# A change to a kernel

A Trainium2 kernel in raw Bass. Each change is traced through the code before it is run; then its result is given, and at the end why.

## The inputs

From the reference program:

~~~python
D_MODEL = 1024
BATCH = 1
SEQ = 1024
DEPTH = 2
DEC_BATCH = 8
DEC_SEQ = 8
PAST_LEN = 1024
PAGE_SIZE = 128
N_EVEN = (DEPTH + 1) // 2
N_ODD = DEPTH // 2
H_A = 8
DH_A = 64
FOX_W = H_A * DH_A
Q_BLOCK = 128
H_B = 8
DH_B = 64
RW_W = H_B * DH_B
R_W = 64
R_A = 64
R_V = 32
R_G = 128
RW_GN_EPS = 64e-5
H_C = 8
DK_C = 128
DV_C = 128
GDN_K = H_C * DK_C
GDN_V = H_C * DV_C
GDN_QKV = 2 * GDN_K + GDN_V
CONV_C = 4
GDN_CHUNK = 64
D_FF = 2816
CONV_F = 3
EPS = 1e-6
FOX_COLS = 4 * FOX_W + H_A
RW_COLS = 3 * RW_W + R_W + R_A + R_G
EV_IN = FOX_COLS + RW_COLS
EV_MIX = FOX_W + RW_W
OD_IN = GDN_QKV + GDN_V + 2 * H_C
kernel_name = 'fox_rwkv7_gdn_convffn_hybrid_step'
F32 = jnp.float32
~~~

The reference program's inputs, by name, type and shape:

~~~text
x_prompt: float32 [1, 1024, 1024]
x_sample: float32 [8, 8, 1024]
cache_fox_k: float32 [1, 80, 128, 8, 64]
cache_fox_v: float32 [1, 80, 128, 8, 64]
cache_fox_logf: float32 [1, 80, 128, 8]
state_rwkv: float32 [1, 8, 8, 64, 64]
state_rwkv_shift: float32 [1, 8, 1792]
state_gdn: float32 [1, 8, 8, 128, 128]
state_gdn_conv: float32 [1, 8, 3, 3072]
state_ffn_conv: float32 [2, 8, 2, 5632]
page_table: int32 [8, 8]
norm_mix: float32 [2, 1024]
norm_ffn: float32 [2, 1024]
norm_out: float32 [1024]
ev_w_in: float32 [1, 1024, 3848]
ev_w_out: float32 [1, 1024, 1024]
fox_b_f: float32 [1, 8]
fox_q_gain: float32 [1, 64]
fox_k_gain: float32 [1, 64]
rw_mu: float32 [1, 1792]
rw_w0: float32 [1, 512]
rw_w2: float32 [1, 64, 512]
rw_a0: float32 [1, 512]
rw_a2: float32 [1, 64, 512]
rw_g2: float32 [1, 128, 512]
rw_k_k: float32 [1, 512]
rw_k_a: float32 [1, 512]
rw_r_k: float32 [1, 8, 64]
rw_ln_w: float32 [1, 512]
rw_ln_b: float32 [1, 512]
rw_v0: float32 [0, 512]
rw_v1: float32 [0, 512, 32]
rw_v2: float32 [0, 32, 512]
od_w_in: float32 [1, 1024, 4112]
od_w_out: float32 [1, 1024, 1024]
gdn_conv_w: float32 [1, 4, 3072]
gdn_A_log: float32 [1, 8]
gdn_dt_bias: float32 [1, 8]
gdn_norm_w: float32 [1, 128]
ffn_w_up: float32 [2, 1024, 5632]
ffn_conv_w: float32 [2, 3, 5632]
ffn_conv_b: float32 [2, 5632]
ffn_w_down: float32 [2, 2816, 1024]
~~~

## The kernel

This version passes the check below. Parts that the changes do not touch are left out, as marked.

~~~python
from contextlib import ExitStack
import concourse.bass as bass
from concourse import mybir
F32 = mybir.dt.float32
F32R = mybir.dt.float32r
I32 = mybir.dt.int32
ACT = mybir.ActivationFunctionType
ALU = mybir.AluOpType
AX = mybir.AxisListType
P = 128
D = 1024
KD = D // P
# ... lines 13 to 19 left out
H, DH = 8, 64
FOX_W = H * DH
FOX_COLS = 4 * FOX_W + H
RW_W = H * DH
R_W, R_A, R_G = 64, 64, 128
RW_COLS = 3 * RW_W + R_W + R_A + R_G
# ... lines 26 to 29 left out
DK = 128
# ... lines 31 to 36 left out
RW_GN_EPS = 64e-5
# ... lines 38 to 62 left out
class Chain:
    def __init__(self, eng, sem, per=0):
        self.eng, self.sem, self.per, self.n, self.base = eng, sem, per, 0, 0
    def turn(self, i):
        self.base, self.n = i * self.per, 0
    def __call__(self, ins):
        self.n += 1
        ins.then_inc(self.sem, 1)
        self.eng.wait_ge(self.sem, self.base + self.n)
    def close(self):
        assert self.n == self.per, (self.n, self.per)
def bc(ap, axis, n):
    shape = list(ap.shape)
    new = ap.unsqueeze(axis)
    shape.insert(axis, n)
    return new.to_broadcast(shape)
# ... lines 79 to 194 left out
def norm(nc, C, name, xT, gain, xh, xl, conv=None):
# ... lines 196 to 204 left out
        (g_in, filled, squared_a, squared_d, summed, meaned, rooted, diagonal, spreads, normed, high, low) = (
            ph.sem(n) for n in ("g_in", "filled", "squared_a", "squared_d", "summed", "meaned", "rooted",
                                "diagonal", "spreads", "normed", "high", "low"))
# ... lines 208 to 276 left out
def project_rows(nc, name, xh, xl, w, cw, n, dst):
    with Phase(nc, name) as ph:
# ... lines 279 to 286 left out
        high, low, summed, evicted, pace = (ph.sem(s) for s in ("high", "low", "summed", "evicted", "pace"))
# ... lines 288 to 362 left out
def project_back(nc, name, srcs, mh, ml, w, xT):
    with Phase(nc, name) as ph:
# ... lines 365 to 370 left out
        high, low, summed, added, pace = (ph.sem(n) for n in ("high", "low", "summed", "added", "pace"))
# ... lines 372 to 433 left out
def turn_conv(nc, C, ph, state, conv_w, conv_b, T1, prev, cw_sb):
# ... lines 435 to 437 left out
    per = 512 // rows
# ... lines 439 to 450 left out
    def tensor(pe):
        pe.wait_ge(got, 16 * (3 if conv_b is not None else 2))
        for f in range(n_tiles):
            at = f // per * 512 + f % per * rows
# ... lines 455 to 457 left out
    def scalar(act):
        act.wait_ge(turned, 1)
        for f0 in range(0, n_tiles, per):
            m = min(per, n_tiles - f0)
            at = f0 // per * 512
# ... lines 463 to 492 left out
def conv_up(nc, C, name, xh, xl, w, taps, cw_sb, prev, tail, dst=None, wd=None, xT=None):
# ... lines 494 to 497 left out
    R = len(slots)
# ... lines 499 to 501 left out
    with Phase(nc, name) as ph:
# ... lines 503 to 507 left out
        cur = ph.sb("cur", [P, 2, nw])
# ... lines 509 to 609 left out
        def _(act):
# ... lines 611 to 614 left out
            def body(i, first):
                for r, (s, half) in enumerate(slots):
# ... lines 617 to 633 left out
                    act.activation(conv[:, b, 0:SEQ], hp[:, b, 0:SEQ], ACT.Identity, bias=bias,
                                   scale=cur[:, b, 0:1])
# ... lines 636 to 700 left out
def fox_prep(nc, C, p, q_gain, k_gain, b_f, qkA, sog, qTs, kTs, lfs, fk, fv, flf):
    A = DH + 2
    N = NT + 1
    with Phase(nc, "fxp") as ph:
# ... lines 705 to 707 left out
        sq = ph.sb("sq", [P, 2, 2 * H * DH])
# ... lines 709 to 857 left out
def fox_prompt(nc, C, qkA, sog, fv, mixT):
    A = DH + 2
    U = 2 * NT
    with Phase(nc, "fx") as ph:
# ... lines 862 to 870 left out
        S = [ph.ps(f"S{b}", [P, 2, 512]) for b in range(2)]
# ... lines 872 to 874 left out
        (v_in, masked, staged, scored, maxed, expd, turned, copied, valued, rinv, gated, o_turned, mixed) = (
            ph.sem(s) for s in ("v_in", "masked", "staged", "scored", "maxed", "expd", "turned", "copied",
                                "valued", "rinv", "gated", "o_turned", "mixed"))
# ... lines 878 to 941 left out
        def _(act):
            act.sem_inc(expd, 2)
            act.sem_inc(mixed, 1)
            def exp(i, u):
                L = (u % NT + 1) * P
                act.wait_ge(maxed, i * U + (u + 1))
                act.activation(pr[:, u % 2, :L], S[u % 2].rearrange("p a b -> p (a b)")[:, :L], ACT.Exp,
                               bias=mx[:, u:u + 1], accum_out=rs[:, u:u + 1]).then_inc(expd, 1)
# ... lines 950 to 966 left out
        def _(dve):
# ... lines 968 to 991 left out
            def finish(i, u):
                hb, qt = divmod(u, NT)
                b = u
                dve.wait_ge(expd, i * U + (u + 3))
# ... lines 996 to 1005 left out
def fox_sample(nc, C, qTs, kTs, lfs, sog, fv, pool_k, pool_v, pool_lf, page_table, mixT):
    HQ = H * TS
    NK = PAST + TS
    with Phase(nc, "fs") as ph:
# ... lines 1010 to 1036 left out
        S = ph.ps("S", [P, 1024])
# ... lines 1038 to 1043 left out
        (table_in, consts, staged, k_turned, k_copied, scored, l_turned, scanned, shifted, expd, p_turned,
         p_copied, valued, masked, o_turned, reduced, gate_turned) = (ph.sem(s) for s in (
             "table_in", "consts", "staged", "k_turned", "k_copied", "scored", "l_turned", "scanned", "shifted",
             "expd", "p_turned", "p_copied", "valued", "masked", "o_turned", "reduced", "gate_turned"))
        dve_step, pace = ph.sem("dve_step"), ph.sem("pace")
# ... lines 1049 to 1082 left out
        def _(pe):
# ... lines 1084 to 1090 left out
            def body(i, b, j):
# ... lines 1092 to 1099 left out
                pe.wait_ge(shifted, i + 1)
# ... lines 1101 to 1116 left out
                pe.wait_ge(expd, i + 1)
# ... lines 1118 to 1128 left out
                pe.wait_ge(masked, i + 1)
# ... lines 1130 to 1136 left out
        def _(act):
            act.wait_ge(gate_turned, 1)
            act.copy(sgT[:], psK[0][:, :, :NS]).then_inc(k_copied, 2)
            def body(i, b, j):
# ... lines 1141 to 1144 left out
                act.wait_ge(shifted, i + 2)
                act.activation(pr[:], st[:], ACT.Exp, bias=mx[:], accum_out=rs[:]).then_inc(expd, 1)
# ... lines 1147 to 1152 left out
        def _(dve):
            dve.sem_inc(scanned, 1)
            dve.sem_inc(shifted, 1)
# ... lines 1156 to 1168 left out
            dve.tensor_scalar(causal[:], causal[:], 1.0, -NEG, ALU.subtract, ALU.mult).then_inc(consts, 1)
            dve.wait_ge(consts, 7)
            def body(i, b, j):
# ... lines 1172 to 1189 left out
                dve.tensor_reduce(mx[:], st[:], AX.X, ALU.max, negate=True).then_inc(shifted, 1)
                dve.wait_ge(expd, i + 1)
                step(dve.reciprocal(ri[:], rs[:]))
                dve.wait_ge(valued, i + 3)
                dve.scalar_tensor_tensor(om[:], O[:HQ, :], ri[:], headmask.rearrange("p h d -> p (h d)"),
                                         ALU.mult, ALU.mult).then_inc(masked, 1)
# ... lines 1196 to 1201 left out
            dve.wait_ge(dve_step, NB * step.per)
            dve.tensor_tensor(mixT[:, 0:4, SEQ:], red[:], sgT[:], ALU.mult)
GROUP = 4
def inverse_buffers(ph, T):
    return {n: [ph.sb(f"{n}{g}", [T, GROUP, T]) for g in range(2)] for n in ("NL", "X", "XT", "PX")}
# ... lines 1207 to 1213 left out
def inverse_pool(pool, C, I, s, NT_, T, levels, i, pace):
    for l in range(levels):
        for g in range(2):
            n = 2 * l + g
            if l:
                pool.wait_ge(s["p_done"], i * (2 * levels) + (n - 1))
            if l == 1:
# ... lines 1221 to 1227 stand in the diff
        return mm
    def half_heads(ps, lhsT, rhs, l, second):
        for h in range(GROUP):
            mm = pe.matmul(half_columns(ps[:T, h * P:h * P + T], l, second, T), lhsT[:, h, :],
                           half_columns(rhs[:, h, :], l, second, T), start=True, stop=True)
        return mm
    for l in range(levels):
        for g in range(2):
            n = 2 * l + g
            bank = 3 * g
            pe.wait_ge(s["n_level"], i * (2 * levels) + (n + 1))
            if l:
                pe.wait_ge(s["x_added"], i * (2 * levels) + (n - 1))
            ident = C["ident"][:T, :T]
            heads(PS[:, bank], I["NL"][g], lambda h: ident if l == 0 else I["X"][g][:, h, :])\
                .then_inc(s["p_done"], 1)
        for g in range(2):
            if l == 0:
                continue
            n = 2 * l + g
            bank = 3 * g
            pe.wait_ge(s["p_copied"], i * (2 * (levels - 1)) + (n - 1))
# ... lines 1250 to 1255 stand in the diff
            n = 2 * l + g
# ... lines 1257 to 1263 stand in the diff
    for l in range(levels):
        for g in range(2):
            n = 2 * l + g
            X, XT = I["X"][g], I["XT"][g]
            if l == 0:
                dve.wait_ge(s["p_done"], i * (2 * levels) + (n + 1))
                dve.tensor_tensor(X[:], bank(3 * g), ident, ALU.add)
                dve.tensor_tensor(XT[:], I["NL"][g][:], ident, ALU.add).then_inc(s["x_added"], 1)
            else:
                dve.wait_ge(s["x_done"], i * (2 * (levels - 1)) + (n - 1))
                if l < levels - 1:
                    x = half_columns(X[:], l, 0, T)
# ... lines 1276 to 1281 stand in the diff
        s = ph.sem("made")
        block = ph.block()
        @block.gpsimd
        def _(pool):
            step = Chain(pool, s)
# ... lines 1287 to 1293 left out
            for l in range(7):
                step(pool.tensor_tensor(C["join"][:, l, :], blocks[:, l + 1, :], blocks[:, l, :], ALU.subtract))
def rwkv_weights(ph):
    R = {n: ph.sb(n, [P, RW_W]) for n in ("k_k", "k_a", "r_k", "ln_w", "ln_b", "g2")}
    R["mu"] = ph.sb("mu", [P, RW_COLS])
    R["wa0"] = ph.sb("wa0", [P, 2, RW_W])
    R["wa2"] = ph.sb("wa2", [P, 2, RW_W])
    return R
def rwkv(nc, C, sample, R, prw, state_in, shift_in, W, mixT, state_out, shift_out):
    T = NS if sample else P
    NSEQ = NB if sample else 1
    levels = 3 if sample else 7
# ... lines 1306 to 1308 left out
    with Phase(nc, "rs" if sample else "rw") as ph:
        cur = ph.sb("cur", [T, RW_COLS])
        pm = ph.sb("prv", [T, 2 * NB * P if sample else RW_COLS])
        prv, mu = pm[:, :RW_COLS], R["mu"][:T]
        raw = cur if sample else ph.sb("raw", [T, RW_COLS])
        rk = prv[:, 0:RW_W] if sample else ph.sb("rk", [T, RW_W])
        par = {n: R[n][:T] for n in ("k_k", "k_a", "r_k", "ln_w", "ln_b")}
        wa0, wa2, g2 = R["wa0"][:T], R["wa2"], R["g2"]
# ... lines 1317 to 1319 left out
        lowT = ph.sb("lowT", [P, 2, T])
        za = ph.sb("za", [T, 2, RW_W])
        g = ph.sb("g", [T, RW_W])
        gp = ph.sb("gp", [T, RW_W])
        e0, e1, e2 = (ph.sb(n, [T, RW_W]) for n in ("e0", "e1", "e2"))
        kk, sq, kf, bb = (ph.sb(n, [T, RW_W]) for n in ("kk", "sq", "kf", "bb"))
        at, rt = e0, e1
        bt, kt = (ph.sb(n, [T, RW_W]) for n in ("bt", "kt"))
        s8, m8, r8, bon = (ph.sb(n, [T, H]) for n in ("s8", "m8", "r8", "bon"))
# ... lines 1329 to 1332 left out
        u0, u = (ph.sb(n, [T, RW_W]) for n in ("u0", "u"))
        S = ph.sb("S", [P, NSEQ, PR, P])
        S0 = None if sample else ph.sb("S0", [P, PR, P])
        pre = ph.sb("pre", [P, NSEQ, PR, P])
        y = ph.sb("y", [T, RW_W])
        if sample:
            sT = ph.sb("sT", [P, PR, 2, T])
            ux = pm.rearrange("p (n b c) -> p n b c", n=2, b=NB)
        I = inverse_buffers(ph, T)
        PS = ph.ps("PS", [P, 8, 512])
# ... lines 1343 to 1349 stand in the diff
        block = ph.block()
        ident = C["ident"]
        def tiles(eng, body):
# ... lines 1353 to 1359 left out
        def heads(ap):
            return ap.rearrange("p (h d) -> p h d", h=H)
        @block.sync
        def _(sp):
            def load(i):
                sp.dma_start(raw[:], prw[bass.ds(i * P + (tok0 + 1), T), :]).then_inc(s["rows_in"], 16)
                sp.dma_start(prv[:], prw[bass.ds(i * P + tok0, T), :]).then_inc(s["rows_in"], 16)
            load(0)
            if not sample:
                sp.dma_start(mu[:], W["mu"].partition_broadcast(T)).then_inc(s["par_in"], 16)
                for n in ("k_k", "k_a", "r_k"):
                    sp.dma_start(par[n][:], W[n].partition_broadcast(T)).then_inc(s["par_in"], 16)
            sp.wait_ge(s["setup"], 1 if sample else 2)
            if not sample:
                sp.dma_start(wa2[0:R_W, 0, :], W["w2"]).then_inc(s["par_in"], 16)
                sp.dma_start(wa2[R_W:, 1, :], W["a2"]).then_inc(s["par_in"], 16)
# ... lines 1376 to 1382 left out
            if sample:
                sp.wait_ge(s["rows_in"], 32)
                sp.dma_start(prv[0:T:TS, :], shift_in).then_inc(s["rows_in"], 16)
            else:
                with sp.Fori(0, NT - 1) as i:
                    sp.wait_ge(s["shifted"], i + 1)
# ... lines 1389 to 1398 left out
        def _(pool):
# ... lines 1400 to 1405 left out
            if not sample:
                made(pool.memset(wa2[:], 0.0))
# ... lines 1408 to 1414 left out
            made(pool.tensor_tensor(mask[:, 0, :], tri[:T, :T], ident[:T, :T], ALU.subtract))
# ... lines 1416 to 1418 left out
            else:
                made(pool.tensor_copy(cols[:, 0:1], C["tri"][:, 63:64]))
                made(pool.tensor_tensor(cols[:, 1:2], C["ones"][:, 0:1], cols[:, 0:1], ALU.subtract))
                made(pool.memset(cols[:, 2:8], 0.0))
# ... lines 1423 to 1429 stand in the diff
                pool.wait_ge(s["differed"], i + 1)
                pool.tensor_tensor(prv[:], prv[:], mu[:], ALU.mult).then_inc(s["mixed_in"], 1)
            def body(i, last):
                step.turn(i)
                pool.wait_ge(s["squared"], i + 1)
                pool.tensor_tensor(r8[:], m8[:], C["half"][:T, :H], ALU.pow).then_inc(s["kk_rooted"], 1)
                pool.wait_ge(s["tilded"], i + 1)
                step(pool.tensor_tensor(rk[:], cur[:, 0:RW_W], kf[:], ALU.mult))
                pool.tensor_tensor(rk[:], rk[:], par["r_k"][:], ALU.mult).then_inc(s["rk_done"], 1)
                if not last:
# ... lines 1440 to 1445 stand in the diff
            mix(0)
            if not sample:
# ... lines 1448 to 1451 left out
        def _(act):
            act.sem_inc(s["tile_done"], 1)
            if not sample:
                act.dma_start(wa0[:, 0, :], W["w0"].partition_broadcast(T)).then_inc(s["par_in"], 16)
                act.dma_start(wa0[:, 1, :], W["a0"].partition_broadcast(T)).then_inc(s["par_in"], 16)
                act.dma_start(g2[:], W["g2"]).then_inc(s["par_in"], 16)
                for n in ("ln_w", "ln_b"):
                    act.dma_start(par[n][:], W[n].partition_broadcast(T)).then_inc(s["par_in"], 16)
            if sample:
                for b in range(NB):
# ... lines 1462 to 1481 stand in the diff
                for n in range(2):
                    ins = act.copy(arT[:, :, n, :], pairs(PS[:, 4 + n, :])[:, :, :T])
                ins.then_inc(s["ar_copied"], 1)
                if sample:
                    act.wait_ge(s["s_turned"], 1)
                    act.copy(sT[:], PS[:, 3, :].rearrange("p (m a t) -> p m a t", m=PR, a=2)).then_inc(s["s0_done"], 1)
                act.wait_ge(s["u0_sum"], i + 1)
                act.copy(u0[:], PS[:T, 6, :]).then_inc(s["u0_done"], 1)
# ... lines 1490 to 1495 stand in the diff
            for b in range(NSEQ):
                act.wait_ge(s["st_turned"], (NB if sample else 0) + b + 1)
                act.copy(pre[:, b], pairs(PS[:, b % 2, :])).then_inc(s["st_copied"], 1)
        @block.tensor
        def _(pe):
# ... lines 1501 to 1511 left out
            def body(i):
                pe.wait_ge(s["gate_in"], i + 1)
                pe.sem_inc(pace, 1)
                for n in range(2):
                    mm = pe.transpose(PS[:, 6, n * T:(n + 1) * T], cur[:, 3 * RW_W + n * P:3 * RW_W + (n + 1) * P],
                                      ident[:T, :T])
# ... lines 1518 to 1524 stand in the diff
                for m in range(PR):
                    mm = pe.matmul(PS[:, 7, m * 8:(m + 1) * 8], gp[:, m * P:(m + 1) * P], cols[:], start=True,
# ... lines 1527 to 1532 stand in the diff
                        mm = pe.transpose(PS[:, 4 + n, m * P:m * P + T], t[:, m * P:(m + 1) * P], ident[:T, :T])
                mm.then_inc(s["turned"], 1)
                pe.wait_ge(s["ar_copied"], i + 1)
                pe.wait_ge(s["bk_copied"], i + 1)
                if sample:
# ... lines 1538 to 1542 left out
                    mm.then_inc(s["s_turned"], 1)
                    pe.wait_ge(s["s0_done"], 1)
# ... lines 1545 to 1553 left out
                pe.wait_ge(s["masked"], i * 4 + 4)
                pe.wait_ge(s["s0_done"], i + 1)
                def with_state(bank, n):
                    for m in range(PR):
                        c = slice(m * P, (m + 1) * P)
                        if sample:
                            pe.matmul(PS[:T, bank, c], sT[:, m, n, :], ident[:], start=True, stop=False)
                        else:
                            pe.matmul(PS[:T, bank, c], arT[:, m, n, :], S0[:, m, :], start=True, stop=False)
                        for h in (2 * m, 2 * m + 1):
                            hc = slice(h * DH, (h + 1) * DH)
                            if n:
                                pe.matmul(PS[:T, bank, hc], LB[:, h, 1, :], u[:, hc], start=False, stop=False)
                            mm = pe.matmul(PS[:T, bank, hc], LK[:, h, n, :],
# ... lines 1568 to 1575 stand in the diff
                    hc = slice(h * DH, (h + 1) * DH)
                    mm = pe.matmul(PS[:T, 7, hc], I["XT"][h // GROUP][:, h % GROUP, :], u0[:, hc], start=True,
                                   stop=True)
                mm.then_inc(s["u_sum"], 1)
                pe.wait_ge(s["u_done"], i + 1)
                if sample:
                    with_state(6, 1).then_inc(s["ys_sum"], 1)
                    for m in range(PR):
                        pe.wait_ge(s["spread"], m + 1)
                        for half in range(2):
                            for n, t in enumerate((bt, kt)):
# ... lines 1587 to 1589 left out
                        mm.then_inc(s["ys_sum"], 1)
                else:
                    with_state(6, 1)
                    for m in range(PR):
                        c = slice(m * P, (m + 1) * P)
                        pe.matmul(PS[:, 0, c], bt[:, c], u[:, c], start=True, stop=False)
                        mm = pe.matmul(PS[:, 0, c], kt[:, c], cur[:, 2 * RW_W + m * P:2 * RW_W + (m + 1) * P],
                                       start=False, stop=True)
                    mm.then_inc(s["ys_sum"], 1)
                pe.wait_ge(s["y_done"], i + 1)
# ... lines 1600 to 1602 left out
                mm.then_inc(s["y_turned"], 1)
            tiles(pe, body)
            pe.wait_ge(s["state_done"], 2 * NB if sample else NT)
            for b in range(NSEQ):
                if b >= 2:
                    pe.wait_ge(s["st_copied"], b - 1)
                for m in range(PR):
                    mm = pe.transpose(PS[:, b % 2, m * P:(m + 1) * P], S[:, b, m, :], ident[:])
# ... lines 1611 to 1617 stand in the diff
            k_, r_, v_ = cur[:, RW_W:2 * RW_W], cur[:, 0:RW_W], cur[:, 2 * RW_W:3 * RW_W]
            def body(i):
# ... lines 1620 to 1626 stand in the diff
                step(dve.tensor_reduce(s8[:], heads(sq[:]), AX.X, ALU.add))
                dve.tensor_scalar(m8[:], s8[:], 1e-6, None, ALU.add).then_inc(s["squared"], 1)
                dve.wait_ge(s["tanhd"], i + 1)
                gd = cur[:, 3 * RW_W + R_W + R_A:]
# ... lines 1631 to 1654 stand in the diff
                dve.wait_ge(s["rk_done"], i + 1)
                step(dve.tensor_reduce(bon[:], heads(rk[:]), AX.X, ALU.add))
                for n in range(4):
# ... lines 1658 to 1662 left out
                    keep = bc(bc(mask.rearrange("p a t -> p (a t)"), 1, 2), 1, 2)
                    dve.copy_predicated(dst, keep.bitcast(I32), src[:, :, :, :2 * T]).then_inc(s["masked"], 1)
                inverse_dve(dve, C, I, inv, PS, T, levels, i)
# ... lines 1666 to 1682 stand in the diff
                        ins = dve.tensor_tensor(S[rows, 0, :, rows], pairs(PS[:, 0, :])[rows, :, rows],
                                                S0[rows, :, rows], ALU.add)
# ... lines 1685 to 1691 stand in the diff
                        if m:
                            dve.wait_ge(s["ys_sum"], m + 1)
                        c = slice(m * P, (m + 1) * P)
                        dve.tensor_tensor(ux[:, 0], bc(u[:, c], 1, NB), seg, ALU.mult)
                        dve.tensor_tensor(ux[:, 1], bc(v_[:, c], 1, NB), seg, ALU.mult).then_inc(s["spread"], 1)
                        dve.wait_ge(s["ys_sum"], m + 2)
                        for q in range(2):
                            rows = slice(q * DH, (q + 1) * DH)
                            src = PS[:, 0:2, :].rearrange("p a (b c) -> p (a b) c", c=P)
                            ins = dve.tensor_tensor(S[rows, :, m, rows], src[rows, :, rows], S[rows, :, m, rows],
                                                    ALU.add)
                        step(ins)
# ... lines 1704 to 1710 stand in the diff
    with Phase(nc, "gg") as ph:
        ba = ph.sb("ba", [P, NT + 1, 2 * H])
        ab = ph.sb("ab", [P, 2, H])
        x, e, l, eb = (ph.sb(n, [P, NT + 1, H]) for n in ("x", "e", "l", "eb"))
        rows_in, loaded, exps, ready, negged = (ph.sem(n) for n in ("rows_in", "loaded", "exps", "ready", "negged"))
        step_sem, zeroed = ph.sem("step"), ph.sem("zeroed")
        block = ph.block()
        cols = slice(GDN_W, GDN_W + 2 * H)
# ... lines 1719 to 1729 left out
        def _(act):
            act.wait_ge(rows_in, 64)
            act.activation(ab[:, 0, :], ab[:, 0, :], ACT.Exp)
            act.activation(eb[:], ba[:, :, 0:H], ACT.Exp, scale=-1.0).then_inc(exps, 1)
            act.wait_ge(negged, 1)
            act.activation(e[:], e[:], ACT.Exp).then_inc(exps, 1)
# ... lines 1736 to 1738 left out
        def _(dve):
            step = Chain(dve, step_sem)
# ... lines 1741 to 1749 left out
def gdn(nc, C, sample, qkv, zba, beta, gate, norm_w, state_in, mixT, state_out):
    T = NS if sample else P
    NSEQ = NB if sample else 1
    levels = 3 if sample else 7
    tok0 = SEQ if sample else 0
    tile0 = NT if sample else 0
    with Phase(nc, "gs" if sample else "gd") as ph:
# ... lines 1757 to 1763 left out
        gt, bt = ph.sb("gt", [T, H]), ph.sb("bt", [T, H])
# ... lines 1765 to 1770 left out
        sq = ph.sb("sq", [T, 2 * H, DK])
        s16, m16, r16 = (ph.sb(n, [T, 2 * H]) for n in ("s16", "m16", "r16"))
        qn, kn, kb, ke, vb, u0, y0, w = (ph.sb(n, [T, H, DK]) for n in ("qn", "kn", "kb", "ke", "vb", "u0", "y0", "w"))
# ... lines 1774 to 1778 left out
        S = ph.sb("S", [P, NSEQ, H, DK])
# ... lines 1780 to 1782 left out
        I = inverse_buffers(ph, T)
        PS = ph.ps("PS", [P, 8, 512])
        inv = inverse_sems(ph)
# ... lines 1786 to 1790 left out
        dve_step, pool_step, pace, pool_pace = (ph.sem(n) for n in ("dve_step", "pool_step", "pace", "pool_pace"))
# ... lines 1792 to 1799 left out
        def two_banks(a, rows=T):
            return PS[:rows, a:a + 2, :].rearrange("p c (h d) -> p (c h) d", d=P)
# ... lines 1802 to 1825 left out
        def _(pool):
# ... lines 1827 to 1835 left out
            def body(i):
# ... lines 1837 to 1839 left out
                pool.tensor_copy(gb[:], bc(gt[:], 2, T)).then_inc(s["spread_g"], 1)
                for c in range(2):
                    pool.wait_ge(s["diffed"], i * 2 + (c + 1))
                    pool.tensor_tensor(gam[:, 4 * c:4 * c + 4, :], gam[:, 4 * c:4 * c + 4, :],
                                       bc(mneg[:], 1, GROUP), ALU.add).then_inc(s["d_masked"], 1)
# ... lines 1845 to 1847 left out
                pool.tensor_tensor(kb[:], kn[:], bc(bt[:], 2, DK), ALU.mult).then_inc(s["scaled"], 1)
# ... lines 1849 to 1853 left out
                pool.wait_ge(s["masked"], i * 2 + 2)
                inverse_pool(pool, C, I, inv, LA[:, :, 0, :], T, levels, i, pool_pace)
                pool.wait_ge(s["qs_sum"], i + 1)
                pool.tensor_tensor(S[:], S[:], bc(etot[:], 3, DK), ALU.mult).then_inc(s["s_scaled"], 1)
# ... lines 1858 to 1860 left out
                pool.tensor_tensor(r16[:, 0:H], m16[:, 0:H], C["half"][:T, :H], ALU.pow).then_inc(s["y_rooted"], 1)
            tiles(pool, body)
        @block.scalar
        def _(act):
            act.sem_inc(s["tile_done"], 1)
            def body(i):
                act.wait_ge(s["z_in"], i * 16 + 16)
                act.activation(zt[:], z[:], ACT.Tanh, scale=0.5).then_inc(s["z_tanh"], 1)
                act.wait_ge(s["g_copied"], i + 1)
# ... lines 1870 to 1879 left out
                for n in range(3):
                    act.wait_ge(s["t_turned"], i * 3 + (n + 1))
                    dst = kT[:] if n == 0 else kqT[:, :, n - 1, :]
                    act.copy(dst, two_banks(2 * n, P)[:, :, :T]).then_inc(s["t_copied"], 1)
                if sample:
                    act.wait_ge(s["st_prod"], 1)
                    act.copy(sT.rearrange("p h a t -> p h (a t)"), two_banks(6, P)).then_inc(s["st_copied"], 1)
                inverse_act(act, I, inv, PS, T, levels, i)
                act.wait_ge(s["w_sum"], i + 1)
                act.copy(w[:], two_banks(6)).then_inc(s["w_done"], 1)
                act.wait_ge(s["y_turned"], i + 1)
# ... lines 1891 to 1894 left out
        def _(pe):
            if sample:
                pe.wait_ge(s["s_in"], 16 * NB)
            def body(i):
# ... lines 1899 to 1941 left out
                def state_product(n):
                    for h in range(H):
                        o = PS[:T, 6 + h // 4, (h % 4) * P:(h % 4 + 1) * P]
                        if sample:
                            mm = pe.matmul(o, sT[:, h, n, :], ident[:], start=True, stop=True)
# ... lines 1947 to 1957 stand in the diff
                for h in range(H):
                    mm = pe.matmul(PS[:T, 6 + h // 4, (h % 4) * P:(h % 4 + 1) * P],
                                   I["XT"][h // GROUP][:, h % GROUP, :], u0[:, h, :], start=True, stop=True)
# ... lines 1961 to 1979 left out
                pe.wait_ge(s["y_done"], i + 1)
# ... lines 1981 to 1983 left out
                mm.then_inc(s["y_turned"], 1)
            tiles(pe, body)
        @block.vector
        def _(dve):
# ... lines 1988 to 1994 left out
            def body(i):
# ... lines 1996 to 2006 left out
                dve.tensor_copy(Gs[:], PS[:T, 7, 0:H]).then_inc(s["g_copied"], 1)
# ... lines 2008 to 2010 left out
                for c in range(2):
                    dve.wait_ge(s["rows_g"], i * 2 + (c + 1))
                    dve.tensor_tensor(gam[:, 4 * c:4 * c + 4, :],
                                      PS[:T, 6 + c, :].rearrange("p (h t) -> p h t", h=GROUP)[:, :, :T],
                                      bc(Gs[:, 4 * c:4 * c + 4], 2, T), ALU.subtract).then_inc(s["diffed"], 1)
# ... lines 2016 to 2018 left out
                dve.tensor_tensor(qn[:], rows[:, 0:H, :], bc(r16[:, 0:H], 2, DK), ALU.mult)
                dve.tensor_tensor(kn[:], rows[:, H:2 * H, :], bc(r16[:, H:], 2, DK), ALU.mult).then_inc(s["normed"], 1)
                step(dve.tensor_tensor(vb[:], rows[:, 2 * H:, :], bc(bt[:], 2, DK), ALU.mult))
                dve.sem_inc(s["v_done"], 1)
                dve.wait_ge(s["gam_done"], i + 1)
                for gr in range(2):
                    dve.wait_ge(s["gram"], i * 2 + (gr + 1))
# ... lines 2026 to 2039 stand in the diff
                if sample:
                    seg = bc(C["blk"][:T, 0:T:TS], 2, DK)
                    for h in range(H):
                        step(dve.tensor_tensor(ux[:], bc(w[:, h, :], 1, NB), seg, ALU.mult))
                        dve.sem_inc(s["ux_done"], 1)
                        dve.wait_ge(s["s_sum"], h + 1)
                        ins = dve.tensor_tensor(S[:, :, h, :], two_banks(2, P), S[:, :, h, :], ALU.add)
                    ins.then_inc(s["state_done"], 1)
                else:
                    dve.wait_ge(s["s_sum"], i + 1)
                    dve.tensor_tensor(S[:, 0], two_banks(2, P), S[:, 0], ALU.add).then_inc(s["state_done"], 1)
                dve.wait_ge(s["ysq_done"], i + 1)
                step(dve.tensor_reduce(s16[:, 0:H], ysq, AX.X, ALU.add))
                dve.tensor_scalar(m16[:, 0:H], s16[:, 0:H], 1.0 / DK, EPS, ALU.mult, ALU.add).then_inc(s["ym_done"], 1)
                dve.wait_ge(s["y_rooted"], i + 1)
                step(dve.tensor_tensor(y, y, bc(r16[:, 0:H], 2, DK), ALU.mult))
                step(dve.tensor_tensor(y, y, bc(gain[:], 1, H), ALU.mult))
                dve.wait_ge(s["z_done"], i + 1)
                dve.tensor_tensor(y, y, zt.rearrange("p (h d) -> p h d", h=H), ALU.mult).then_inc(s["y_done"], 1)
                step.close()
            tiles(dve, body)
def trunk(nc, I, O, scratch):
# ... lines 2062 to 2064 left out
    with Phase(nc, "trunk") as top:
        C = {k: top.sb(k, [P, P]) for k in ("ident", "ones", "tri", "half", "blk", "blk_low", "blk_tri")}
# ... lines 2067 to 2079 left out
        with Phase(nc, "even_mix") as ph:
# ... lines 2081 to 2095 left out
            with Phase(nc, "rwt") as rp:
                R = rwkv_weights(rp)
# ... lines 2098 to 2159 left out
def kernel(**inputs):
# ... lines 2161 to 2170 left out
    I = {n: nc.dram_tensor("in_" + n, arrays[n].shape, mybir.dt.from_np(arrays[n].dtype), kind="ExternalInput").ap()
# ... lines 2172 to 2186 left out
~~~

## The check

Each version is built for the chip and then run in the instruction-level simulator with its race detector on. The run must end, and the outputs must be finite and agree with the reference within bounds. A version can fail by a data race, a semaphore race, a deadlock, NaN or inf, wrong values, a read of memory that it has not written, or a refusal by the build. The simulator fills memory that was never written with NaN and refuses most reads of bytes that still belong to an earlier tile.

## Change 1, to the kernel above

~~~diff
--- before.py
+++ after.py
@@ -1221,7 +1221,7 @@
                 pool.wait_ge(s["x_added"], i * (2 * levels) + (n - 1))
             pool.tensor_tensor(I["NL"][g][:], NT_[:, g * GROUP:(g + 1) * GROUP, :],
                                bc(C["join"][:T, l, :T], 1, GROUP), ALU.mult).then_inc(s["n_level"], 1)
-def inverse_pe(pe, C, I, s, PS, T, levels, i):
+def inverse_pe(pe, C, I, s, PS, T, levels, i, between):
     def heads(ps, lhsT, rhs):
         for h in range(GROUP):
             mm = pe.matmul(ps[:T, h * P:h * P + T], lhsT[:, h, :], rhs(h), start=True, stop=True)
@@ -1250,6 +1250,7 @@
             if l < levels - 1:
                 half_heads(PS[:, bank + 1], I["XT"][g], I["PX"][g], l, 0)
             half_heads(PS[:, bank + 2], I["PX"][g], I["XT"][g], l, 1).then_inc(s["x_done"], 1)
+        between(l)
 def inverse_act(act, I, s, PS, T, levels, i):
     for l in range(1, levels):
         for g in range(2):
@@ -1257,7 +1258,7 @@
             act.wait_ge(s["p_done"], i * (2 * levels) + (n + 1))
             act.copy(I["PX"][g][:], PS[:T, 3 * g, :].rearrange("p (h t) -> p h t", h=GROUP)[:, :, :T])\
                 .then_inc(s["p_copied"], 1)
-def inverse_dve(dve, C, I, s, PS, T, levels, i):
+def inverse_dve(dve, C, I, s, PS, T, levels, i, between=None):
     ident = bc(C["ident"][:T, :T], 1, GROUP)
     def bank(n):
         return PS[:T, n, :].rearrange("p (h t) -> p h t", h=GROUP)[:, :, :T]
@@ -1276,6 +1277,8 @@
                     dve.tensor_tensor(x, half_columns(bank(3 * g + 1), l, 0, T), x, ALU.add)
                 x = half_columns(XT[:], l, 1, T)
                 dve.tensor_tensor(x, half_columns(bank(3 * g + 2), l, 1, T), x, ALU.add).then_inc(s["x_added"], 1)
+        if between:
+            between(l)
 def build_join(nc, C):
     with Phase(nc, "join") as ph:
         blocks = ph.sb("blocks", [P, 8, P])
@@ -1343,7 +1346,7 @@
         inv = inverse_sems(ph)
         names = ("par_in pre_in setup rows_in differed mixed_in shifted tanhd gate_in low_turned low_copied lowrank za_done "
                  "zt_done g_copied logw_done summed gp_done expd squared kk_rooted tilded turned ar_copied bk_copied gram "
-                 "masked s0_done u0_sum u0_done u_sum u_done ys_sum s_turned rk_done y_read vr_done y_rooted yn_done y_done y_turned "
+                 "masked s0_done u0_sum u0_done u_sum u_done ys_sum s_turned rk_done centred y_squared vr_done y_rooted vg_done low_shifted y_done y_turned "
                  "tile_done spread state_done st_turned st_copied out").split()
         s = {n: ph.sem(n) for n in names}
         dve_step, pool_step, pace, dve_pace = (ph.sem(n) for n in ("dve_step", "pool_step", "pace", "dve_pace"))
@@ -1423,7 +1426,7 @@
                 made(pool.tensor_tensor(cen[:], C["tri"][:], C["tri"][:, 63:64].to_broadcast([P, P]), ALU.subtract))
             if not sample:
                 pool.wait_ge(s["par_in"], 16 * 11)
-            step = Chain(pool, pool_step, per=1)
+            step = Chain(pool, pool_step, per=3)
             def mix(i):
                 pool.wait_ge(s["rows_in"], i * 32 + (48 if sample else 32))
                 pool.tensor_tensor(prv[:], prv[:], raw[:], ALU.subtract).then_inc(s["differed"], 1)
@@ -1440,6 +1443,11 @@
                     mix(i + 1)
                 pool.wait_ge(s["masked"], i * 4 + 4)
                 inverse_pool(pool, C, I, inv, LB[:, :, 0, :], T, levels, i, pace)
+                pool.wait_ge(s["g_copied"], i + 1)
+                pool.tensor_tensor(rk[:], g[:], par["ln_w"][:], ALU.mult)
+                step(pool.tensor_tensor(heads(kk[:]), heads(cur[:, 2 * RW_W:3 * RW_W]), bc(bon[:], 2, DH), ALU.mult))
+                step(pool.tensor_tensor(kk[:], kk[:], par["ln_b"][:], ALU.add))
+                pool.tensor_tensor(kk[:], kk[:], g[:], ALU.mult).then_inc(s["vg_done"], 1)
                 pool.wait_ge(s["vr_done"], i + 1)
                 pool.tensor_tensor(r8[:], m8[:], C["half"][:T, :H], ALU.pow).then_inc(s["y_rooted"], 1)
                 step.close()
@@ -1462,20 +1470,21 @@
                     act.wait_ge(s["st_turned"], b + 1)
                     act.copy(S[:, b], pairs(PS[:, b % 2, :])).then_inc(s["state_done"], 1)
             def body(i):
-                act.wait_ge(s["shifted"], i + 1)
+                act.wait_ge(s["low_shifted"], i + 1)
                 act.activation(cur[:, 3 * RW_W:3 * RW_W + R_W], cur[:, 3 * RW_W:3 * RW_W + R_W], ACT.Tanh)
                 act.activation(cur[:, 3 * RW_W + R_W + R_A:], cur[:, 3 * RW_W + R_W + R_A:], ACT.Tanh, scale=0.5)\
                     .then_inc(s["tanhd"], 1)
                 act.wait_ge(s["low_turned"], i + 1)
                 act.copy(lowT[:], PS[:, 6, :2 * T].rearrange("p (a t) -> p a t", a=2)).then_inc(s["low_copied"], 1)
-                act.wait_ge(s["lowrank"], i + 1)
+                for n in range(2):
+                    act.wait_ge(s["za_done"], i * 2 + (n + 1))
+                    act.activation(za[:, n, :], za[:, n, :], ACT.Tanh, scale=0.5).then_inc(s["zt_done"], 1)
+                act.wait_ge(s["lowrank"], i * 3 + 3)
                 act.copy(g[:], PS[:T, 2, :]).then_inc(s["g_copied"], 1)
-                act.wait_ge(s["za_done"], i + 1)
-                act.activation(za[:], za[:], ACT.Tanh, scale=0.5).then_inc(s["zt_done"], 1)
                 act.wait_ge(s["gp_done"], i + 1)
-                act.activation(e1[:], PS[:T, 3, :], ACT.Exp)
-                act.activation(e2[:], PS[:T, 3, :], ACT.Exp, scale=-1.0)
-                act.activation(e0[:], gp[:], ACT.Exp)
+                act.activation(e1[:], PS[:T, 3, :], ACT.Exp).then_inc(s["expd"], 1)
+                act.activation(e2[:], PS[:T, 3, :], ACT.Exp, scale=-1.0).then_inc(s["expd"], 1)
+                act.activation(e0[:], gp[:], ACT.Exp).then_inc(s["expd"], 1)
                 act.activation(ecm[:], PS[:, 7, :PR * 8].rearrange("p (m c) -> p m c", m=PR), ACT.Exp)\
                     .then_inc(s["expd"], 1)
                 act.wait_ge(s["turned"], i + 1)
@@ -1490,6 +1499,8 @@
                 inverse_act(act, I, inv, PS, T, levels, i)
                 act.wait_ge(s["u_sum"], i + 1)
                 act.copy(u[:], PS[:T, 7, :]).then_inc(s["u_done"], 1)
+                act.wait_ge(s["centred"], i + 1)
+                act.activation(sq[:], y[:], ACT.Square).then_inc(s["y_squared"], 1)
                 act.wait_ge(s["y_turned"], i + 1)
                 act.copy(mixT[:, :, bass.ds(i * P + tok0, T)], pairs(PS[:, 2, :])[:, :, :T]).then_inc(s["tile_done"], 1)
             tiles(act, body)
@@ -1518,7 +1529,8 @@
                 mm.then_inc(s["low_turned"], 1)
                 pe.wait_ge(s["low_copied"], i + 1)
                 for n in range(2):
-                    pe.matmul(PS[:T, n, :], lowT[:, 0, :], wa2[:, n, :], start=True, stop=True)
+                    pe.matmul(PS[:T, n, :], lowT[:, 0, :], wa2[:, n, :], start=True, stop=True)\
+                        .then_inc(s["lowrank"], 1)
                 pe.matmul(PS[:T, 2, :], lowT[:, 1, :], g2[:], start=True, stop=True).then_inc(s["lowrank"], 1)
                 pe.wait_ge(s["logw_done"], i + 1)
                 pe.matmul(PS[:T, 3, :], cen[:], gp[:], start=True, stop=True)
@@ -1527,6 +1539,7 @@
                                    stop=True)
                 mm.then_inc(s["summed"], 1)
                 pe.wait_ge(s["tilded"], i + 1)
+                pe.wait_ge(s["expd"], i * 4 + 4)
                 pe.sem_inc(pace, 1)
                 for n, t in enumerate((at, rt, bt, kt)):
                     for m in range(PR):
@@ -1568,8 +1581,10 @@
                                            cur[:, 2 * RW_W + h * DH:2 * RW_W + (h + 1) * DH], start=False,
                                            stop=(h % 2 == 1))
                     return mm
-                with_state(6, 0).then_inc(s["u0_sum"], 1)
-                inverse_pe(pe, C, I, inv, PS, T, levels, i)
+                def between(l):
+                    if l == 0:
+                        with_state(6, 0).then_inc(s["u0_sum"], 1)
+                inverse_pe(pe, C, I, inv, PS, T, levels, i, between)
                 pe.wait_ge(s["u0_done"], i + 1)
                 pe.wait_ge(inv["x_added"], i * (2 * levels) + 2 * levels)
                 for h in range(H):
@@ -1611,7 +1626,7 @@
                 mm.then_inc(s["st_turned"], 1)
         @block.vector
         def _(dve):
-            step = Chain(dve, dve_step, per=23 if sample else 21)
+            step = Chain(dve, dve_step, per=18 if sample else 16)
             if not sample:
                 dve.wait_ge(s["par_in"], 16 * 11)
             dve.wait_ge(s["setup"], 7 if sample else 11)
@@ -1620,7 +1635,10 @@
                 step.turn(i)
                 dve.wait_ge(s["mixed_in"], i + 1)
                 dve.wait_ge(s["tile_done"], i + 1)
-                dve.tensor_tensor(cur[:], prv[:], raw[:], ALU.add).then_inc(s["shifted"], 1)
+                low = slice(3 * RW_W, RW_COLS)
+                dve.tensor_tensor(cur[:, low], prv[:, low], raw[:, low], ALU.add).then_inc(s["low_shifted"], 1)
+                rkv = slice(0, 3 * RW_W)
+                dve.tensor_tensor(cur[:, rkv], prv[:, rkv], raw[:, rkv], ALU.add).then_inc(s["shifted"], 1)
                 dve.wait_ge(s["shifted"], i + 1)
                 step(dve.tensor_tensor(kk[:], k_, par["k_k"][:], ALU.mult))
                 step(dve.tensor_tensor(sq[:], kk[:], kk[:], ALU.mult))
@@ -1631,24 +1649,29 @@
                 dve.tensor_scalar(gd, gd, 0.5, 0.5, ALU.mult, ALU.add).then_inc(s["gate_in"], 1)
                 dve.wait_ge(s["kk_rooted"], i + 1)
                 step(dve.tensor_tensor(heads(kk[:]), heads(kk[:]), bc(r8[:], 2, DH), ALU.mult))
-                dve.wait_ge(s["lowrank"], i + 1)
-                dve.tensor_tensor(za[:], PS[:T, 0:2, :], wa0[:], ALU.add).then_inc(s["za_done"], 1)
-                dve.wait_ge(s["zt_done"], i + 1)
+                for n in range(2):
+                    dve.wait_ge(s["lowrank"], i * 3 + (n + 1))
+                    dve.tensor_tensor(za[:, n, :], PS[:T, n, :], wa0[:, n, :], ALU.add).then_inc(s["za_done"], 1)
+                dve.wait_ge(s["zt_done"], i * 2 + 1)
                 dve.tensor_scalar(gp[:], za[:, 0, :], 0.5 * RW_DECAY, 0.5 * RW_DECAY, ALU.mult, ALU.add)\
                     .then_inc(s["logw_done"], 1)
+                dve.wait_ge(s["zt_done"], i * 2 + 2)
                 step(dve.tensor_scalar(za[:, 1, :], za[:, 1, :], 0.5, 0.5, ALU.mult, ALU.add))
                 step(dve.scalar_tensor_tensor(kf[:], za[:, 1, :], 1.0, par["k_a"][:], ALU.subtract, ALU.mult))
                 step(dve.scalar_tensor_tensor(kf[:], kf[:], 1.0, k_, ALU.add, ALU.mult))
                 step(dve.tensor_tensor(bb[:], kk[:], za[:, 1, :], ALU.mult))
                 dve.wait_ge(s["summed"], i + 1)
                 dve.tensor_tensor(gp[:], PS[:T, 3, :], gp[:], ALU.subtract).then_inc(s["gp_done"], 1)
-                dve.wait_ge(s["expd"], i + 1)
+                dve.wait_ge(s["expd"], i * 4 + 1)
+                dve.tensor_tensor(rt[:], r_, e1[:], ALU.mult)
+                dve.wait_ge(s["expd"], i * 4 + 2)
+                dve.tensor_tensor(bt[:], bb[:], e2[:], ALU.mult)
+                dve.tensor_tensor(kt[:], kf[:], e2[:], ALU.mult)
+                dve.wait_ge(s["expd"], i * 4 + 3)
+                dve.scalar_tensor_tensor(at[:], kk[:], -1.0, e0[:], ALU.mult, ALU.mult).then_inc(s["tilded"], 1)
+                dve.wait_ge(s["expd"], i * 4 + 4)
                 if not sample:
                     dve.tensor_tensor(S0[:], S[:, 0], bc(ecm[:, :, 0], 2, P), ALU.mult).then_inc(s["s0_done"], 1)
-                dve.tensor_tensor(rt[:], r_, e1[:], ALU.mult)
-                dve.scalar_tensor_tensor(at[:], kk[:], -1.0, e0[:], ALU.mult, ALU.mult)
-                dve.tensor_tensor(bt[:], bb[:], e2[:], ALU.mult)
-                dve.tensor_tensor(kt[:], kf[:], e2[:], ALU.mult).then_inc(s["tilded"], 1)
                 dve.wait_ge(s["turned"], i + 1)
                 dve.tensor_copy(bT[:], pairs(PS[:, 6, :])[:, :, :T])
                 dve.tensor_copy(kT[:], pairs(PS[:, 7, :])[:, :, :T]).then_inc(s["bk_copied"], 1)
@@ -1666,17 +1689,7 @@
                 dve.wait_ge(s["ys_sum"], i + 1)
                 step(dve.tensor_reduce(s8[:], heads(PS[:T, 6, :]), AX.X, ALU.add))
                 step(dve.tensor_scalar(s8[:], s8[:], -1.0 / DH, None, ALU.mult))
-                step(dve.tensor_tensor(heads(y[:]), heads(PS[:T, 6, :]), bc(s8[:], 2, DH), ALU.add))
-                step(dve.tensor_tensor(sq[:], y[:], y[:], ALU.mult))
-                step(dve.tensor_reduce(s8[:], heads(sq[:]), AX.X, ALU.add))
-                dve.tensor_scalar(m8[:], s8[:], 1.0 / DH, RW_GN_EPS, ALU.mult, ALU.add).then_inc(s["vr_done"], 1)
-                step(dve.tensor_tensor(heads(sq[:]), heads(v_), bc(bon[:], 2, DH), ALU.mult))
-                dve.wait_ge(s["y_rooted"], i + 1)
-                step(dve.tensor_tensor(heads(y[:]), heads(y[:]), bc(r8[:], 2, DH), ALU.mult))
-                step(dve.tensor_tensor(y[:], y[:], par["ln_w"][:], ALU.mult))
-                step(dve.tensor_tensor(y[:], y[:], par["ln_b"][:], ALU.add))
-                step(dve.tensor_tensor(y[:], y[:], sq[:], ALU.add))
-                dve.wait_ge(s["g_copied"], i + 1)
+                dve.tensor_tensor(heads(y[:]), heads(PS[:T, 6, :]), bc(s8[:], 2, DH), ALU.add).then_inc(s["centred"], 1)
                 if not sample:
                     for q in range(2):
                         rows = slice(q * DH, (q + 1) * DH)
@@ -1685,7 +1698,6 @@
                     step(ins)
                     step(dve.tensor_tensor(S[:, 0], S[:, 0], bc(ecm[:, :, 1], 2, P), ALU.mult))
                     dve.sem_inc(s["state_done"], 1)
-                    dve.tensor_tensor(y[:], y[:], g[:], ALU.mult).then_inc(s["y_done"], 1)
                 else:
                     seg = bc(cols[:], 2, P)
                     for m in range(PR):
@@ -1704,7 +1716,14 @@
                     for m in range(PR):
                         ins = dve.tensor_tensor(S[:, :, m, :], S[:, :, m, :], bc(ecm[:, m, :], 2, P), ALU.mult)
                     ins.then_inc(s["state_done"], NB)
-                    dve.tensor_tensor(y[:], y[:], g[:], ALU.mult).then_inc(s["y_done"], 1)
+                dve.wait_ge(s["y_squared"], i + 1)
+                step(dve.tensor_reduce(s8[:], heads(sq[:]), AX.X, ALU.add))
+                dve.tensor_scalar(m8[:], s8[:], 1.0 / DH, RW_GN_EPS, ALU.mult, ALU.add).then_inc(s["vr_done"], 1)
+                dve.wait_ge(s["y_rooted"], i + 1)
+                step(dve.tensor_tensor(heads(y[:]), heads(y[:]), bc(r8[:], 2, DH), ALU.mult))
+                dve.wait_ge(s["vg_done"], i + 1)
+                step(dve.tensor_tensor(y[:], y[:], rk[:], ALU.mult))
+                dve.tensor_tensor(y[:], y[:], kk[:], ALU.add).then_inc(s["y_done"], 1)
                 step.close()
             tiles(dve, body)
 def gdn_gates(nc, C, zba, A_log, dt_bias, beta, gate):
@@ -1947,11 +1966,14 @@
                         else:
                             mm = pe.matmul(o, kqT[:, h, n, :], S[:, 0, h, :], start=True, stop=True)
                     return mm
-                state_product(0).then_inc(s["ks_sum"], 1)
-                pe.wait_ge(s["ks_done"], i + 1)
-                state_product(1).then_inc(s["qs_sum"], 1)
+                def between(l):
+                    if l == 0:
+                        state_product(0).then_inc(s["ks_sum"], 1)
+                    elif l == 1:
+                        pe.wait_ge(s["ks_done"], i + 1)
+                        state_product(1).then_inc(s["qs_sum"], 1)
                 pe.wait_ge(s["masked"], i * 2 + 2)
-                inverse_pe(pe, C, I, inv, PS, T, levels, i)
+                inverse_pe(pe, C, I, inv, PS, T, levels, i, between)
                 pe.wait_ge(s["u0_done"], i + 1)
                 pe.wait_ge(inv["x_added"], i * (2 * levels) + 2 * levels)
                 pe.wait_ge(s["qs_done"], i + 1)
@@ -2026,14 +2048,17 @@
                     src = PS[:T, 4 * gr:4 * gr + 2, :].rearrange("p c (m x) -> p (c m) x", m=2)[:, :, :2 * T]
                     dve.tensor_tensor(LA[:, 4 * gr:4 * gr + 4], src.rearrange("p h (a t) -> p h a t", a=2),
                                       bc(gam[:, 4 * gr:4 * gr + 4, :], 2, 2), ALU.mult).then_inc(s["masked"], 1)
-                dve.wait_ge(s["ks_sum"], i + 1)
                 eG = bc(eg[:, 0, :], 2, DK)
-                dve.tensor_tensor(u0[:], two_banks(6), eG, ALU.mult).then_inc(s["ks_done"], 1)
-                dve.wait_ge(s["ks_done"], i + 1)
-                dve.tensor_tensor(u0[:], u0[:], vb[:], ALU.subtract).then_inc(s["u0_done"], 1)
-                dve.wait_ge(s["qs_sum"], i + 1)
-                dve.tensor_tensor(y0[:], two_banks(6), eG, ALU.mult).then_inc(s["qs_done"], 1)
-                inverse_dve(dve, C, I, inv, PS, T, levels, i)
+                def between(l):
+                    if l == 0:
+                        dve.wait_ge(s["ks_sum"], i + 1)
+                        dve.tensor_tensor(u0[:], two_banks(6), eG, ALU.mult).then_inc(s["ks_done"], 1)
+                        dve.wait_ge(s["ks_done"], i + 1)
+                        dve.tensor_tensor(u0[:], u0[:], vb[:], ALU.subtract).then_inc(s["u0_done"], 1)
+                    elif l == 1:
+                        dve.wait_ge(s["qs_sum"], i + 1)
+                        dve.tensor_tensor(y0[:], two_banks(6), eG, ALU.mult).then_inc(s["qs_done"], 1)
+                inverse_dve(dve, C, I, inv, PS, T, levels, i, between)
                 dve.wait_ge(s["o_sum"], i + 1)
                 dve.tensor_tensor(y, two_banks(0), y0[:], ALU.add).then_inc(s["o_done"], 1)
                 dve.wait_ge(s["s_scaled"], i + 1)
~~~

### Trace

1. The diff, hunk by hunk.
- `inverse_pe` gains `between`, called at the end of each level; `inverse_dve` gains an optional `between`.
- rwkv semaphore names: `y_read` and `yn_done` go; `centred`, `y_squared`, `vg_done` and `low_shifted` arrive.
- rwkv Pool: `per` 1 to 3; `rk` = g·ln_w and `kk` = (v·bon+ln_b)·g are written after the inverse.
- rwkv Scalar: waits `low_shifted`; the tanh of `za` is in two halves; `g` is copied later; `expd` counts 4 per tile; `sq` = y² follows `centred`.
- rwkv PE: `lowrank` counts 3 per tile; it waits for `expd`; `with_state(6, 0)` moves into `between(0)`.
- rwkv Vector: `per` 23/21 to 18/16; `cur` is written in two parts; `za` in halves; the tilded products are reordered; the normalization tail moves behind the state update and reads `rk` and `kk`.
- gdn PE and Vector: state products and their consumers move into `between(0)` and `between(1)`.

2. Chain counts. The old Vector tail had ten steps: reduce, scale, centre, square, reduce, v·bon, r8, ln_w, ln_b, add. The new tail has five: reduce, scale, reduce, r8, y·rk. That is five fewer, so 21 becomes 16 and 23 becomes 18. Pool has one step on `rk` plus two on `kk`, which is 3. `step.close()` holds on both.

3. Does Scalar read `cur` too early? Its tanh touches columns 1536 and up, which `low = slice(3 * RW_W, RW_COLS)` covers before `low_shifted`. Vector's second write covers 0 to 1536, disjoint from it. `shifted` rides on the later instruction of Vector's in-order queue, so the reload of `raw` still follows both reads. Closed by `dve.wait_ge(s["tanhd"], i + 1)` for `gd`.

4. Low-rank halves. For tile 0 `lowrank` reaches 1, 2, 3 for banks 0, 1, 2. Vector reads bank 0 at 1 and bank 1 at 2, Scalar reads bank 2 at 3. While Vector reads bank 0, PE writes bank 1 or 2, so there is no same-bank access. `zt_done` reaches 1 before `za[:, 0]` is used and 2 before `za[:, 1]`. At tile 1 the values are 4, 5, 6 and 3, 4; at tile 7 they are 22, 23, 24 and 15, 16. Is bank 2 still being read when PE reuses it? The copy to `g` precedes all four `expd` increments on Scalar, and PE waits for `i * 4 + 4` before the transposes.

5. Exponentials. `rt` is `e1` and `at` is `e0`. Vector overwrites `e1` after `expd` 1, `e2` is read after 2, and `e0` is overwritten after 3. Scalar writes none of them again in the tile. The last activation reads bank 7 for `ecm`, and the transposes of `kt` write bank 7. The hazard closes with `pe.wait_ge(s["expd"], i * 4 + 4)`. In the prompt, `S0` is formed after `expd` 4, and PE takes it only past `s0_done`.

6. Could `between` in rwkv hang? At l = 0 PE needs `n_level` 1 and 2, issued by Pool without waiting on PE. Then `with_state(6, 0)` fills bank 6. The inverse uses banks 0 to 5. Scalar waits `u0_sum` before `inverse_act`, whose first product is needed only at l = 1. PE reaches `u0_sum` before l = 1. No cycle.

7. gdn. PE at l = 0 gives `ks_sum`; Vector finishes its l = 0, waits for it and raises `ks_done`. At the end of l = 1 PE waits for `ks_done`, which Vector raised before its own l = 1. `qs_sum` then frees Vector's `between(1)`. Banks 6 and 7 are free after `masked`, which PE now awaits before both products. With three sample levels, levels 0 and 1 exist. `u0` and `y0` are complete before `u0_done` and `qs_done`. Pool waits for `qs_sum` after its inverse; level 2's `n_level` does not depend on it. Closed.

8. Square on Scalar. It waits for `centred`, reads `y` and writes `sq`. Vector waits for `y_squared` before reducing `sq` and before altering `y`. `s8` was an input of the centring instruction, whose completion precedes `y_squared`. Closed.

9. `kk` on Pool. Vector's last reads of `kk` come before `tilded`, and Pool has passed `masked`, raised later on Vector. `bon` is stepped before `masked`. `v` in `cur` is not overwritten until the next tile, behind `vg_done`. The dependent Pool operations are separated by steps. `g` is guarded by `g_copied`. The first write, to `rk`, completes before the later `vg_done` on each core's queue, so Vector's read follows it.

10. Who else writes the bytes of `rk`? In the prompt it is its own buffer. In the sample the lines are `pm = ph.sb("prv", [T, 2 * NB * P if sample else RW_COLS])`, `prv = pm[:, :RW_COLS]` and `rk = prv[:, 0:RW_W] if sample`. With NB = 8, `pm` has 2048 columns and `rk` is columns 0 to 511. But `ux = pm.rearrange("p (n b c) -> p n b c", n=2, b=NB)`, so `ux[:, 0]` is columns 0 to 1023 of the same buffer. `rk` lies entirely inside it.

11. Is Pool's new write to `rk` ordered with `dve.tensor_tensor(ux[:, 0], bc(u[:, c], 1, NB), seg, ALU.mult)`? Pool's last signal before the write is `n_level` 6, on the preceding NL instruction. From it the chain runs through PE, Vector's final `x_added`, `u_sum`, `u_done`, `ys_sum`, the centring, then `ux` at m = 0. None of these awaits the `rk` write. `vg_done` is the first signal that covers it, with `y_rooted` behind; Vector waits for both only after the whole m loop. In the other direction, Pool waits only on `g_copied` before the write, not on any `spread`. The two writes to columns 0 to 511 are therefore unordered. Before the change `rk` was dead after `bon`, so the overlay was harmless.

12. Consequence in values. If Pool writes first, four rounds of `ux` destroy g·ln_w, and `dve.tensor_tensor(y[:], y[:], rk[:], ALU.mult)` multiplies by u·segment. If Pool writes late, it can instead corrupt the `ux` that PE reads in the state update. Both are wrong, but the unordered pair comes before that multiplication.

13. Weighing. The counters, the bank use and the moved inverse work close. The overlay of `rk` and `ux` in the sample phase does not: Pool and Vector write the same SBUF columns with no semaphore between them. Wrong values follow as a second fault, met later. The forecast is a data race.

Verdict before the run: it fails with a data race (chance of passing: 4 in 100).

### Result

The version failed with a data race.

~~~text
RaceCondition: Single-core race (core 0)
WRITE(rs_prv) without proper synchronization with prior op WRITE(rs_prv) which is Pool instruction #325, but this WRITE is only synchronized with Pool instructions through #324.
Prior Instruction I-5151 :  PL TensorTensor wait:S[rs_g_copied]>=1 out=[dt.float32@rs_prv_set:[[2048, 64], [1, 512]]] in=[dt.float32@rs_g_set:[[512, 64], [1, 512]], dt.float32@rwt_ln_w_set:[[512, 64], [1, 512]]] op=AluOpType.mult 
Current Instruction I-5614 : DVE TensorTensor out=[dt.float32@rs_prv_set:[[2048, 64], [1, 1024]]] in=[dt.float32@rs_u_set:[[512, 64], [0, 8], [1, 128]], dt.float32@rs_cols_set:[[8, 64], [1, 8], [0, 128]]] op=AluOpType.mult 
~~~

## Trying a fix

Steps 10 and 11 found it: Pool #325, I-5151, writes `rk`, the message's 512 columns of `rs_prv`; Vector's I-5614 writes `ux[:, 0]`, its 1024, synchronized only through #324. The product needs bytes outside `pm`; `kf`, dead after `rk_done`, supplies them without new space.

~~~diff
--- before.py
+++ after.py
@@ -1445,5 +1445,5 @@
                 inverse_pool(pool, C, I, inv, LB[:, :, 0, :], T, levels, i, pace)
                 pool.wait_ge(s["g_copied"], i + 1)
-                pool.tensor_tensor(rk[:], g[:], par["ln_w"][:], ALU.mult)
+                pool.tensor_tensor(kf[:], g[:], par["ln_w"][:], ALU.mult)
                 step(pool.tensor_tensor(heads(kk[:]), heads(cur[:, 2 * RW_W:3 * RW_W]), bc(bon[:], 2, DH), ALU.mult))
                 step(pool.tensor_tensor(kk[:], kk[:], par["ln_b"][:], ALU.add))
@@ -1723,5 +1723,5 @@
                 step(dve.tensor_tensor(heads(y[:]), heads(y[:]), bc(r8[:], 2, DH), ALU.mult))
                 dve.wait_ge(s["vg_done"], i + 1)
-                step(dve.tensor_tensor(y[:], y[:], rk[:], ALU.mult))
+                step(dve.tensor_tensor(y[:], y[:], kf[:], ALU.mult))
                 dve.tensor_tensor(y[:], y[:], kk[:], ALU.add).then_inc(s["y_done"], 1)
                 step.close()
~~~

`kf` has its own buffer in both phases. Its readers finish before Pool's write: Vector's `kt` product precedes `tilded`, and Pool's own product is stepped. Vector reads the new value behind `vg_done` and rewrites `kf` only in the next tile. No count or space changes. A left-out alias of `kf`, or a fault after I-5614 that the race hid, remains possible, but passing is likely. Chance of passing: 86 in 100.

The patched version passed the check.

The run confirms that with both hunks the sample phase passes without the race, in the simulator, not on a chip; neither hunk was run alone. The patch cures the fault: on the printed lines `kf` shares no bytes with `ux`, and the forecast names a left-out alias as its open risk. No wait is added and no overlap or other part of the change is given up. The try's "The product needs bytes outside `pm`" is too strict: on the printed lines, a Pool wait in the sample phase for the last `ys_sum` of the loop over `m`, placed before the write, would also order it behind `ux`. That was not run.

## Why change 1 failed

Two engines' writes to the same bytes need a semaphore path between them. The message reports a breach of that rule, and the Trainium skill's architecture page also calls unsynchronized concurrent access to the same memory a real hazard. In the passing kernel `rk` held only r·k and then its product with `r_k`, was covered by `rk_done` and was dead once `bon` was reduced, so the overlay was free. A chip would be harmed if Pool wrote first: `ux` would destroy g·ln_w.

The trace in hindsight. The forecast was right, by the right cause; steps 10 and 11 decided it. Step 11 has two false phrases. "Pool waits only on `g_copied` before the write": it also waits for `masked` and the inverse's `p_done` and `x_added`, though on no `spread`. "`vg_done` is the first signal that covers it": the two Chain steps on `kk` increment `pool_step` earlier, but Vector does not wait on it. Neither alters the finding. The wrong values of step 12 were not run in the failing version, and the patched version's values agree with the reference.

To carry over. When a change gives a dead scratch buffer a new, later use, look up every view of its allocation in each mode, and check that the other views' reads and writes are ordered with the new write, and that their writes stay out until its last read.
